# A change to a kernel

A Trainium2 kernel in raw Bass. Each change is traced through the code before it is run; then its result is given, and at the end why.

## The inputs

From the reference program:

~~~python
D_MODEL = 1024
BATCH = 1
SEQ = 512
DEPTH = 2
D_MIX = D_MODEL
GROUP = D_MIX // 4
HEAD_DIM = 64
N_HEADS = GROUP // HEAD_DIM
D_IN = 10 * GROUP
CONV_WIDTH = 31
RET_CHUNK = 128
RET_ROT_THETA = 10000.0
MOBA_BLOCK = 256
MOBA_TOPK = 3
MOBA_QCHUNK = 64
ROPE_THETA = 500000.0
ROT_DIM = HEAD_DIM // 4
POOL_WINDOWS = (2, 4, 8, 16)
POOL_GROUP = GROUP // len(POOL_WINDOWS)
D_FF = -(-8 * D_MODEL // (3 * 256)) * 256
NEG = -1e30
kernel_name = "hybrid_parallel_conv_ret_moba_pool"
_drawn_inputs = setup_inputs
def setup_inputs(seed: int = 0) -> dict:
    key = jax.random.key(seed)
    ks = jax.random.split(key, 24)
    f32 = jnp.float32
    nrm = lambda k, shp, sc: jax.random.normal(k, shp, f32) * sc
    L = DEPTH
    return {
        "x": nrm(ks[0], (BATCH, SEQ, D_MODEL), 1.0),
        "attn_pre_g": 1.0 + nrm(ks[1], (L, D_MODEL), 0.05),
        "w_in": nrm(ks[2], (L, D_MODEL, D_IN), D_MODEL ** -0.5),
        "conv_w": nrm(ks[3], (L, CONV_WIDTH, GROUP), CONV_WIDTH ** -0.5),
        "conv_b": nrm(ks[4], (L, GROUP), 0.02),
        "conv_ln_g": 1.0 + nrm(ks[5], (L, GROUP), 0.05),
        "conv_ln_b": nrm(ks[6], (L, GROUP), 0.02),
        "ret_gn_g": 1.0 + nrm(ks[7], (L, GROUP), 0.05),
        "ret_gn_b": nrm(ks[8], (L, GROUP), 0.02),
        "pool_w": nrm(ks[9], (L, len(POOL_WINDOWS), POOL_GROUP, POOL_GROUP), POOL_GROUP ** -0.5),
        "pool_b": nrm(ks[10], (L, GROUP), 0.02),
        "pool_scale": 1.0 + nrm(ks[11], (L, GROUP), 0.1),
        "w_out": nrm(ks[12], (L, D_MIX, D_MODEL), D_MIX ** -0.5),
        "attn_post_g": 1.0 + nrm(ks[13], (L, D_MODEL), 0.05),
        "ffn_pre_g": 1.0 + nrm(ks[14], (L, D_MODEL), 0.05),
        "w_gate": nrm(ks[15], (L, D_MODEL, D_FF), D_MODEL ** -0.5),
        "w_up": nrm(ks[16], (L, D_MODEL, D_FF), D_MODEL ** -0.5),
        "w_down": nrm(ks[17], (L, D_FF, D_MODEL), D_FF ** -0.5),
        "ffn_post_g": 1.0 + nrm(ks[18], (L, D_MODEL), 0.05),
    }
def setup_inputs(seed=0):
    import zlib
    import numpy as np
    out = dict(_drawn_inputs(seed))
    spreads = {}
    factors = {'conv_ln_b': 4.734, 'ret_gn_b': 5.349, 'pool_b': 2.938}
    for name, (base, spread) in spreads.items():
        noise = np.random.default_rng([zlib.crc32(name.encode()), seed]).standard_normal(out[name].shape)
        drawn = base * np.exp(spread * noise) if base else spread * noise
        out[name] = __import__('jax').numpy.asarray(drawn.astype(out[name].dtype))
    for name, factor in factors.items():
        out[name] = (out[name] * factor).astype(out[name].dtype)
    return out
~~~

## The kernel

This version passes the check below. Parts that the changes do not touch are left out, as marked.

~~~python
import math
from contextlib import ExitStack
import concourse.bass as bass
from concourse import mybir
F32 = mybir.dt.float32
F16 = mybir.dt.float16
BF16 = mybir.dt.bfloat16
I32 = mybir.dt.int32
ALU = mybir.AluOpType
ACT = mybir.ActivationFunctionType
AX_X = mybir.AxisListType.X
P = 128
DM = 1024
S = 512
L = 2
KT = DM // P
HALF = S // 2
NT = S // P
G = DM // 4
HD = 64
NH = G // HD
CW = 31
# ... lines 23 to 25 left out
SLOT = 2048
PARTS = 4
RAW = SLOT // PARTS
NRAW = 8
EARLY = 2 * PARTS
QUADS = 32
W_SCALE = 1024.0
A_SCALE = 32.0
UNSCALE = 1.0 / (W_SCALE * A_SCALE)
# ... lines 35 to 45 left out
SLOTS = DN0 + N_DN
# ... lines 47 to 61 left out
UNIT_AT = {(slot, t): i for i, (slot, tiles) in enumerate(UNITS) for t in tiles}
FIRST_OF = {slot: min(UNIT_AT[slot, t] for t in TILES) for slot in range(SLOTS)}
LAST_OF = {slot: max(UNIT_AT[slot, t] for t in TILES) for slot in range(SLOTS)}
HIDDEN = [(slot - GU0, tiles) for slot, tiles in UNITS if GU0 <= slot < DN0]
HS_AT = ((1, 1), (0, 0), (1, 0), (0, 1))
HS_SUM = (1, 3, 2, 4)
HS_SIGN = (1.0, -1.0, 1.0, 1.0)
HIDDEN_AT = {(f, t): i for i, (f, tiles) in enumerate(HIDDEN) for t in tiles}
PAIR = (0, 2, 6, 4)
assert len(UNIT_AT) == NT * SLOTS
def fast(n):
    return n % SLOTS - GU0 in FAST
QUAD0, BEFORE, holder = [], [], {}
top = 0
for n in range(L * SLOTS):
    if fast(n) and any((top + q) % QUADS == QUADS - 1 for q in (1, 3, 5)):
        top += 1
    places = [(top + q) % QUADS for q in range(7 if fast(n) else 4)]
    QUAD0.append(top)
    BEFORE.append(max([holder[p] for p in places if p in holder], default=-1))
    for p in places:
        holder[p] = n
    top += len(places)
# ... lines 85 to 91 stand in the diff
    for i in range(FIRST_OF[GU0], FIRST_OF[DN0]):
        FREED_BY[l * NU + i] = []
        while n // SLOTS * NU + LAST_OF[BEFORE[n] % SLOTS] <= l * NU + i and BEFORE[n] // SLOTS == n // SLOTS:
            FREED_BY[l * NU + i].append(n)
            n += 1
    REST.append(range(n, min((l + 1) * SLOTS + 4, L * SLOTS)))
TICK0 = []
TICKS = 0
for slot, tiles in UNITS:
    TICK0.append(TICKS)
    TICKS += 2 * KT if slot < OUT0 or GU0 <= slot < DN0 else 4
OUT_TICK = TICK0[FIRST_OF[OUT0]]
GU_TICK = TICK0[FIRST_OF[GU0]]
DN_TICK = TICK0[UNIT_AT[DN0 + N_DN - DN_TAIL, 0]]
AT = [
    {
        ("pre_T", 2): 57, ("pre_T", 3): 58, ("moba_T", 0): 96, ("moba_T", 1): 107, ("moba_stage", 0): 124,
        ("moba_stage", 1): 134, ("moba_T", 2): 150, ("moba_stage", 2): 158, ("moba_stage", 3): 164,
        ("moba_stage", 4): 174, ("moba_stage", 5): 176, ("moba_Y", 0): 179, ("moba_T", 3): 180,
        ("moba_stage", 6): 184, ("conv_T", 0): 186, ("moba_stage", 7): 208, ("ret_T", 0): 211,
        ("conv_Y", 0): 211, ("ret_S", 0): 212, ("ret_O", 0): 217, ("ret_T", 1): 219, ("moba_stage", 8): 221,
        ("ret_S", 1): 225, ("ret_O", 1): 229, ("moba_stage", 9): 258, ("ret_T", 2): 277,
        ("moba_stage", 10): 280, ("ret_S", 2): 280, ("moba_stage", 11): 285, ("moba_Y", 1): 293,
# ... lines 115 to 134 left out
for name, cols in (("cw", 2 * CW), ("cb", 2),
# ... lines 136 to 138 left out
PARX = {}
PARX_COLS = 0
PARX_FROM = (("lng", "lng", 2, 1.0 / RS), ("lng_half", "lng", 2, 0.5 / RS), ("lnb_half", "lnb", 2, 0.5),
             ("gng", "gng", 2, 1.0 / RS), ("pbs", "pb", 2, 1.0))
for name, _, cols, _ in PARX_FROM:
    PARX[name] = PARX_COLS
    PARX_COLS += cols
CST = {}
CST_COLS = 0
for name, cols in (("ident", P), ("tri", P), ("ident16", P // 2),
                   ("neg16", P // 2), ("rqc", NT * NH * 32), ("rqs", NT * NH * 32),
                   ("rkc", NT * NH * 32), ("rks", NT * NH * 32), ("mc", NT * NH * 8), ("ms", NT * NH * 8),
                   ("adj", 2 * 16)):
    CST[name] = CST_COLS
    CST_COLS += cols
def trunk_program(nc, x, weights, params, gains, pool_w, consts, out):
    with ExitStack() as ctx:
        def sb(name, shape, dt=F32):
            return ctx.enter_context(nc.sbuf_tensor(name, shape, dt))
        def sem(name):
            return ctx.enter_context(nc.semaphore(name))
        xs = sb("xs", [P, NT, DM])
        hT = sb("hT", [P, 2, KT, S], F16)
# ... lines 162 to 174 stand in the diff
        par = sb("par", [P, L, PAR_COLS])
        parx = sb("parx", [P, L, PARX_COLS])
        bd = sb("bd", [P, L, 2, P])
        small = sb("small", [P, 172])
        ps = ctx.enter_context(nc.psum_tensor("ps", [P, 8 * 512], F32))
        bank = [ps[:, 512 * i:512 * (i + 1)] for i in range(8)]
        def C(name):
            at = CST[name]
            nxt = min([v for v in CST.values() if v > at] + [CST_COLS])
            return cst[:, at:nxt]
        ident, tri = C("ident"), C("tri")
        ident16, neg16 = C("ident16").bitcast(BF16), C("neg16").bitcast(BF16)
        fT = U[:, :].bitcast(F16).rearrange("p (h f t) -> p h f t", h=2, f=FT)
        def carve(buf, sizes):
            at, got = 0, []
            for n in sizes:
                got.append(buf[:, at:at + n])
                at += n
            return got
        (ycat_w, ubuf_w, rv_w, mv_w, mqk_w, mkT_w, mqT_w, o_w, th_w, state_w) = carve(
            U, [KT * S, 2 * (16 + S), NT * G, NT * G, 2 * 2 * G, 2 * S, 2 * 2 * P, 2 * G, 2 * HALF, 2 * P])
        ycat = ycat_w.bitcast(F16).rearrange("p (h k t) -> p h k t", h=2, k=KT)
        ubuf = ubuf_w.rearrange("p (c t) -> p c t", c=2)
# ... lines 198 to 207 left out
        sm = sm_w.rearrange("p (h t) -> p h t", h=4)
        pr_w, pT_w = gbc[:, 0, :], gbc[:, 1, :]
        pr = pr_w.rearrange("p (b t) -> p b t", b=2)
        pT = pT_w.rearrange("p (b j t) -> p b j t", b=2, j=NT)
        t2_w, t4_w, t8, pooled_w = carve(Z, [2 * (HALF + 14), 2 * (HALF + 12), HALF + 8, 2 * HALF])
        t2 = t2_w.rearrange("p (c t) -> p c t", c=2)
        t4 = t4_w.rearrange("p (c t) -> p c t", c=2)
        pooled = pooled_w.rearrange("p (c t) -> p c t", c=2)
        (rz_w, cn_w, yb_w, m1, m2, hb_w, ca_w, mo_w) = carve(
            E, [2 * HALF, 2 * G, 2 * HALF, 2 * HALF, 2 * HALF, 2 * (CW - 1 + S), 2 * HALF, 2 * G])
        mo = mo_w.rearrange("p (t c) -> p t c", t=2)
        rz = rz_w.rearrange("p (c t) -> p c t", c=2)
        cn = cn_w.rearrange("p (t c) -> p t c", t=2)
        ybuf = yb_w.rearrange("p (c t) -> p c t", c=2)
        hbuf = hb_w.rearrange("p (c t) -> p c t", c=2)
        cacc = ca_w.rearrange("p (c t) -> p c t", c=2)
        state = state_w.rearrange("p (c e) -> p c e", c=2)
        sil = R[:, 0:2 * S].rearrange("p (b t) -> p b t", b=2)
        fbuf = R[:, 2 * S:4 * S].rearrange("p (b t) -> p b t", b=2)
        m_at = 6 * HALF
        xn = [E[:, m_at:m_at + DM], E[:, 4672 - 4 - DM:4672 - 4]]
        h32 = U[:, 6656:6656 + 4 * DM].rearrange("p (i j k t) -> p i j k t", i=2, j=2, k=KT // 2)
# ... lines 230 to 235 stand in the diff
        def half(s):
            return slice(HALF * s, HALF * (s + 1))
        def span(tiles):
            return slice(P * tiles[0], P * (tiles[-1] + 1))
        def tok(t):
            return slice(P * t, P * (t + 1))
        def b256(b):
            return bank[b][:, :].rearrange("p (c t) -> p c t", c=2)
        def b128(b):
            return bank[b][:, :].rearrange("p (c t) -> p c t", c=4)
        def par_col(l, name, c):
            return par[:, l, PAR[name] + c:PAR[name] + c + 1]
        def px(l, name, c):
            return parx[:, l, PARX[name] + c:PARX[name] + c + 1]
        def pair(t):
            return ps[:, 512 * PAIR[t]:512 * (PAIR[t] + 2)]
        ident_in = sem("ident_in")
        gain_in = [sem(f"gain_in{b}") for b in range(2)]
        consts_in = sem("consts_in")
        params_in = sem("params_in")
        maps_in = sem("maps_in")
        x_in = [sem(f"x_in{t}") for t in range(NT)]
        zeros_sb = sem("zeros_sb")
        hi_split = sem("hi_split")
        lo_split = sem("lo_split")
# ... lines 261 to 307 left out
        mq_sb = sem("mq_sb")
        mk_sb = sem("mk_sb")
        mrot = sem("mrot")
        mv_sb = sem("mv_sb")
        mT_ps = sem("mT_ps")
        mkT_sb = sem("mkT_sb")
        mS_ps = sem("mS_ps")
        mM = sem("mM")
        mP = sem("mP")
        mPT_ps = sem("mPT_ps")
        mPT_sb = sem("mPT_sb")
        mPV = sem("mPV")
        mO_sb = sem("mO_sb")
        mY_ps = sem("mY_ps")
        moba_hi = sem("moba_hi")
        moba_y = sem("moba_y")
        sil_done = sem("sil_done")
        f_sb = sem("f_sb")
        f_hi = sem("f_hi")
        f_lo = sem("f_lo")
        dn_half = sem("dn_half")
        h32_in = sem("h32_in")
        h_sum = sem("h_sum")
# ... lines 331 to 336 stand in the diff
        u_sb = sem("u_sb")
        p7_ps = sem("p7_ps")
        v_sb = sem("v_sb")
        c12_ps = sem("c12_ps")
        c22_ps = sem("c22_ps")
        out_ready = sem("out_ready")
        stored = sem("stored")
        raw_in = [sem(f"raw_in{i}") for i in range(NRAW)]
        early_in = [sem(f"early_in{i}") for i in range(EARLY)]
        def unit_no(l, slot, s):
            return l * NU + UNIT_AT[(slot, 2 * s + 1)] + 1
        def tile_no(l, slot, t):
            return l * NU + UNIT_AT[(slot, t)] + 1
        def slot_free(n):
            return l_of(n) * NU + LAST_OF[n % SLOTS] + 1
        def l_of(n):
            return n // SLOTS
        def hs(l, s):
            return 2 * l + s + 1
        def ts(l, t):
            return NT * l + t + 1
        def ths(l, t, h):
            return NH * (NT * l + t) + h + 1
# ... lines 360 to 373 left out
                return two_halves(b), two_halves(b + 2)
            return bank[b][:, :], bank[b + 1][:, :]
        def like_gu(f, buf):
            return buf.rearrange("p (b t) -> p b t", b=2) if f in FAST else buf
        def fast_no(l, f):
            return FAST_NO[l * SLOTS + GU0 + f] + 1
        def quad(n, q, p):
            return ring[:, (QUAD0[n] + q) % QUADS, p, :]
        def quads2(n, q, p):
            at = (QUAD0[n] + q) % QUADS
            return ring[:, at:at + 2, p, :]
        def yno(kind, l, t):
            return NT * (2 * l + (kind == "fpost")) + t
        def xno(kind, l, t):
            return NT * (2 * l + (kind == "fpre")) + t
        def raw_part(i):
            return slice(RAW * i, RAW * (i + 1))
        def raw_home(n):
            if PARTS <= n < PARTS + EARLY:
                e = n - PARTS
                return ycat_w[:, raw_part(e)], early_in[e], 16
            m = n if n < PARTS else n - EARLY
            return raw[:, m % NRAW, :], raw_in[m % NRAW], 16 * (m // NRAW + 1)
# ... lines 397 to 402 stand in the diff
        block = ctx.enter_context(nc.Block())
        @block.sync
        def _(sp):
            def gain_load(g, l):
                sp.dma_start(gbc[:, g % 2, :], gains[l, g, :, :]).then_inc(gain_in[g % 2], 16)
            sp.dma_start(xs[:, 0, :], x[tok(0), :]).then_inc(x_in[0], 16)
            gain_load(1, 0)
            sp.dma_start(ident, consts[:, 0:P]).then_inc(ident_in, 16)
            sp.dma_start(xs[:, 1, :], x[tok(1), :]).then_inc(x_in[1], 16)
            for n in range(PARTS * L * SLOTS):
                l, at = n // (PARTS * SLOTS), n % (PARTS * SLOTS)
                if n == PARTS:
                    sp.dma_start(par[:, :, :], params).then_inc(params_in, 16)
                dst, landed, _ = raw_home(n)
                if n >= NRAW + PARTS + EARLY:
                    sp.wait_ge(lo_split, raw_freed(n - NRAW))
# ... lines 419 to 424 stand in the diff
                if n == 3 * PARTS - 1:
                    sp.dma_start(cst[:, P:], consts[:, P:]).then_inc(consts_in, 16)
                    sp.wait_ge(dve_tick, 1)
                    for i in range(L):
                        for g in range(4):
                            r = slice(HD * (g % 2), HD * (g % 2) + HD)
                            sp.dma_start(bd[r, i, g // 2, r], pool_w[i, g, :, :]).then_inc(maps_in, 16)
                if at == PARTS * (GU0 + 3) - 1:
                    sp.wait_ge(mPT_ps, ths(l, NT - 1, NH - 1))
                    gain_load(0, l)
                    sp.wait_ge(mPV, ths(l, NT - 1, NH - 1))
                    gain_load(3, l)
                if at == PARTS * (GU0 + 20) - 1:
                    sp.wait_ge(x_upd, yno("post", l, NT - 1) + 1)
                    gain_load(2, l)
                    if l + 1 < L:
                        sp.wait_ge(xn_sb, xno("fpre", l, NT - 1) + 1)
                        gain_load(1, l + 1)
            for i in range(2 * NT):
                t, cols = i // 2, slice(512 * (i % 2), 512 * (i % 2 + 1))
                sp.wait_ge(out_ready, i + 1)
                sp.dma_start(out[tok(t), cols], xs[:, t, cols]).then_inc(stored, 16)
            sp.wait_ge(stored, 32 * NT)
        SCALED = L * (len(PARX_FROM) + 1)
        @block.gpsimd
        def _(pool):
            pool.wait_ge(params_in, 16)
            for l in range(L):
                for name, source, cols, scale in PARX_FROM:
                    nc.gpsimd.tensor_scalar(parx[:, l, PARX[name]:PARX[name] + cols],
                                            par[:, l, PAR[source]:PAR[source] + cols], scale, 1.0, ALU.mult,
                                            ALU.mult).then_inc(setup_done, 1)
            for l in range(L):
                cw = par[:, l, PAR["cw"]:PAR["cw"] + 2 * CW]
                nc.gpsimd.tensor_scalar(cw, cw, 0.5 * UNSCALE, 1.0, ALU.mult, ALU.mult).then_inc(setup_done, 1)
            pool.wait_ge(setup_done, SCALED)
            for l in range(L):
# ... lines 462 to 467 stand in the diff
            freed_by = [None] * 8
            def take(b, sem, value):
                if freed_by[b] is not None:
                    pe.wait_ge(*freed_by[b])
                freed_by[b] = (sem, value)
            def split3(dst, w, a, first, last, weights_still, **kw):
                for i, (pw, pa) in enumerate(((0, 0), (0, 1), (1, 0))):
                    st, mv_ = (w[pw], a[pa]) if weights_still else (a[pa], w[pw])
                    ins = mm(dst, st, mv_, start=first and i == 0, stop=last and i == 2, **kw)
                return ins
            def transpose(dst, src):
                return nc.tensor.transpose(dst, src, ident)
            def last_read(l, slot, s):
                if slot >= GU0:
                    return f_sb, fno(l, slot - GU0, 2 * s)
                return {CONV_A: (hb_sb, hs(l, s)), CONV_G: (glu_th, hs(l, s)), RQ: (rot_done, 2 * hs(l, s) - 1),
                        RK: (rot_done, 2 * hs(l, s)), RV: (rv_sb, hs(l, s)), POOL: (pool_u, hs(l, s)),
                        MQ: (mq_sb, hs(l, s)), MK: (mk_sb, hs(l, s)), MV: (mv_sb, hs(l, s)),
                        RG: (ret_g, hs(l, s))}[slot]
            def unit(l, i, between):
                slot, tiles = UNITS[i]
                s, t = tiles[0] // 2, tiles[0]
                between(0)
                by_parts = l == 0 and i == 0
                if FIRST_OF[slot] == i and not by_parts:
                    pe.wait_ge(lo_split, PARTS * (l * SLOTS + slot + 1))
                wide = slot < OUT0 or GU0 <= slot < DN0
                def w(p, k, cols):
# ... lines 496 to 498 left out
                    return quad(n, 2 * k + cols.start // RAW, p)
# ... lines 500 to 502 left out
                if slot < OUT0:
                    b = unit_bank(slot, s)
                    take(b, *last_read(l, slot, s))
                    for c in range(2):
                        for k in range(KT):
# ... lines 508 to 511 left out
                            if by_parts and c == 0 and k % 2 == 0:
                                pe.wait_ge(lo_split, k // 2 + 1)
# ... lines 514 to 520 left out
                elif slot - GU0 in FAST:
                    last = seven_products(l, slot - GU0, lambda part: between(part))
                elif wide:
# ... lines 524 to 535 left out
                else:
# ... lines 537 to 542 left out
                    src = ycat if kind == "post" else fT
                    final = (l, slot, t) == (L - 1, SLOTS - 1, NT - 1)
                    for i, (m, c) in enumerate([(i // 2, i % 2) if final else (i % 2, i // 2) for i in range(4)]):
# ... lines 546 to 551 left out
                        last = split3(bank[PAIR[t] + m][:, :], [w(0, c, cols), w(1, c, cols)],
                                      [src[:, 0, k, tok(t)], src[:, 1, k, tok(t)]], n == 0 and c == 0,
# ... lines 554 to 557 left out
            def seven_products(l, f, between):
# ... lines 559 to 567 left out
                def product(b, q, a, first, last):
                    for k in range(KT // 2):
                        cols = slice(P * k, P * (k + 1))
                        for j, (pw, pa) in enumerate(((0, 0), (0, 1), (1, 0))):
# ... lines 572 to 583 left out
                product(be, Q_X1, hs_(0), True, True)
                between(4)
                pe.wait_ge(p1_copied, i)
                product(bb, Q_X3, hs_(1), False, True).then_inc(p6_ps, 1)
# ... lines 588 to 647 left out
            def to_channels(b, src, done):
                for c in range(2):
                    for t in range(2):
                        last = transpose(b256(b)[:, c, tok(t)], src[:, t, P * c:P * (c + 1)])
# ... lines 652 to 748 left out
            def wake(n):
                for _ in range(n):
# ... lines 751 to 757 left out
            for l in range(L):
                for i in range(NU):
                    unit(l, i, lambda part: small_products(l, TICK0[i] + part))
        @block.scalar
        def _(act):
            A = nc.scalar.activation
            def copy(dst, src, scale=1.0):
                return A(dst, src, ACT.Copy, scale=scale)
            def square_y(kind, l, t):
# ... lines 767 to 772 left out
                A(sink[:, :], pair(t), ACT.Square, scale=UNSCALE * DM ** -0.5,
                  accum_out=ssq[:, t:t + 1]).then_inc(y_sq, 1)
            def square_x(kind, l, t):
# ... lines 776 to 781 left out
                A(pair(t), xs[:, t, :], ACT.Square, scale=DM ** -0.5,
                  accum_out=ssq[:, 4 + t:5 + t]).then_inc(x_sq, 1)
            def h_hi_of(kind, l, t):
# ... lines 785 to 787 left out
                copy(hT[:, 0, :, tok(t)], pair(t).rearrange("p (k t) -> p k t", k=KT),
                     A_SCALE / RN).then_inc(h_hi, 1)
            def hi_of(src, ready, kt, l, s, scale, done):
                act.wait_ge(ready, hs(l, s) * (2 if ready is pool_y32 else 1))
                copy(ycat[:, 0, kt:kt + 2, half(s)], src, scale).then_inc(done, 1)
            th_read, ybuf_read = [], []
            def th_free(reader):
                for sem_, value in th_read:
                    act.wait_ge(sem_, value)
                th_read[:] = [reader]
            def ybuf_free(reader):
                for sem_, value in ybuf_read:
                    act.wait_ge(sem_, value)
# ... lines 801 to 809 left out
            def affine(dst, src, scale, bias):
                return A(dst, src, ACT.Identity, scale=scale, bias=bias)
# ... lines 812 to 844 left out
            def from_unit(l, slot, s, dst, done):
                act.wait_ge(unit_done, unit_no(l, slot, s))
                copy(dst, b256(unit_bank(slot, s)), UNSCALE).then_inc(done, 1)
            def ret_T_copy(l, t):
# ... lines 849 to 851 left out
                copy(rT, b128(4)).then_inc(retT_sb, 1)
            def ret_O_copy(l, t):
# ... lines 854 to 856 left out
                copy(osb[:, t % 2, :], bank[5][:, 0:G]).then_inc(retO_sb, 1)
            def moba_in(l, s, q):
# ... lines 859 to 862 left out
                copy(mqk[:, q, :, :], b256(unit_bank(slot, s)),
                     UNSCALE * (HD ** -0.5 if q == 0 else 1.0)).then_inc(done, 1)
            def m_T_copy(l, t):
# ... lines 866 to 870 left out
                copy(mqT[:, t % 2, :, :], b128(4)[:, 0:2, :]).then_inc(mqT_sb, 1)
                copy(mkT[:, :, tok(t)], b128(4)[:, 2:4, :]).then_inc(mkT_sb, 1)
            def m_exp(l, t, h):
# ... lines 874 to 881 left out
                A(pr[:, h % 2, 0:w], bank[(4, 6)[h % 2]][:, 0:w], ACT.Exp, bias=nms[:, c:c + 1],
                  accum_out=sums[:, c:c + 1]).then_inc(mP, 1)
            def m_PT_copy(l, t, h):
# ... lines 885 to 888 left out
                copy(pT[:, h % 2, 0:t + 1, :], b128(5)[:, 0:t + 1, :]).then_inc(mPT_sb, 1)
# ... lines 890 to 906 left out
            def hidden_hi(l, f, tiles):
                n = fno(l, f, tiles[0])
                act.wait_ge(f_sb, n)
                copy(fT[:, 0, f, span(tiles)], fbuf[:, n % 2, 0:P * len(tiles)]).then_inc(f_hi, 1)
            def h32_copy(l, t):
                act.wait_ge(h_lo, xno("fpre", l, t) + 1)
                copy(h32_by_tile[:, t // 2, :, P * (t % 2):P * (t % 2 + 1)],
                     pair(t).rearrange("p (k t) -> p k t", k=KT), A_SCALE / RN).then_inc(h32_in, 1)
            def hS_hi_of(l, c):
                act.wait_ge(h_sum, 4 * l + HS_SUM[c])
                copy(hS[c][:, 0], h32[:, HS_AT[c][0], HS_AT[c][1]], HS_SIGN[c]).then_inc(hS_hi, 1)
            def p1_copy(l, f):
                i = fast_no(l, f)
                act.wait_ge(p1_ps, i)
                copy(bank[gu_bank(f) + 1][:, 0:HALF], bank[gu_bank(f)][:, 0:HALF]).then_inc(p1_copied, 1)
            def u_copy(l, f):
# ... lines 923 to 926 left out
                copy(u_w, bank[gu_bank(f) + 1][:, 0:HALF]).then_inc(u_sb, 1)
            def v_copy(l, f):
# ... lines 929 to 932 left out
                copy(v_w, bank[gu_bank(f) + 1][:, 0:HALF]).then_inc(v_sb, 1)
# ... lines 934 to 939 left out
            def main_steps(l, i0, i1):
                for i in range(i0, i1):
                    f, _ = HIDDEN[i]
# ... lines 943 to 952 left out
                    split_hi_chunks(new, 3, 4)
                    if f in FAST:
                        v_copy(l, f)
                silu(l, *HIDDEN[i1 - 1])
                split_hi(*FREED_BY[l * NU + FIRST_OF[GU0] + i1 - 1])
                hidden_hi(l, *HIDDEN[i1 - 1])
            def split_hi_chunk(n, part):
                if n >= L * SLOTS:
                    return
                if BEFORE[n] >= 0 and part == 0:
                    act.wait_ge(unit_done, slot_free(BEFORE[n]))
                i = PARTS * n + part
                if not fast(n):
                    src, landed, value = raw_home(i)
                    act.wait_ge(landed, value)
                    copy(quad(n, part, 0), src, W_SCALE).then_inc(hi_split, 1)
                elif part == 0:
                    src, landed, value = raw_home(i)
                    act.wait_ge(landed, value)
                    copy(quad(n, Q_A11, 0), src, W_SCALE).then_inc(hi_split, 1)
                elif part == 1:
                    for j in (1, 2):
                        _, landed, value = raw_home(i + j)
# ... lines 976 to 984 stand in the diff
                        split_hi_chunk(n, part)
            def split_hi_chunks(slots, c0, c1):
                k = PARTS * len(slots)
                for c in range(k * c0 // 4, k * c1 // 4):
                    split_hi_chunk(slots[c // PARTS], c % PARTS)
            square_x("pre", 0, 0)
            square_x("pre", 0, 1)
            split_hi(0)
            h_hi_of("pre", 0, 0)
            h_hi_of("pre", 0, 1)
            split_hi(1, 2)
            act.wait_ge(setup_done, SCALED + L)
            split_hi(3)
            for l in range(L):
                square_x("pre", l, 2)
                square_y("fpost", l - 1, 3)
                square_x("pre", l, 3)
                z = l * SLOTS
                split_hi(z + 4)
                h_hi_of("pre", l, 2)
                moba_in(l, 0, 0)
                h_hi_of("pre", l, 3)
# ... lines 1007 to 1104 left out
            for m in range(2):
# ... lines 1106 to 1108 left out
                A(sink[:, 512 * m:512 * (m + 1)], bank[PAIR[NT - 1] + m][:, :], ACT.Square, scale=UNSCALE * DM ** -0.5,
                  accum_out=ssq[:, NT - 1 + 4 * m:NT + 4 * m]).then_inc(y_sq, 1)
        @block.vector
        def _(dve):
# ... lines 1113 to 1120 left out
            def rsqrt(cols, fill=None):
                xx, tt, yy = rsx[:, cols], rst[:, cols], rsy[:, cols]
                after()
                tick(V.tensor_scalar(yy.bitcast(I32), xx.bitcast(I32), -0.5, RSQRT_MAGIC, ALU.mult, ALU.add))
                for step, c in enumerate((-3.0, -12.0, -768.0)):
                    n = ticks[0]
                    if fill:
                        fill()
                    after(n)
                    if cols.stop - cols.start == 2:
                        for i in (cols.start, cols.start + 1):
                            n = tick(V.tensor_scalar(rst[:, i:i + 1], rsy[:, i:i + 1], rsy[:, i:i + 1],
                                                     rsx[:, i:i + 1], ALU.mult, ALU.mult))
                    else:
                        n = tick(V.tensor_tensor(tt, yy, yy, ALU.mult))
                        if fill:
                            fill()
                        after(n)
                        n = tick(V.tensor_tensor(tt, tt, xx, ALU.mult))
                    if fill:
                        fill()
                    after(n)
                    ins = V.scalar_tensor_tensor(out=yy, in0=tt, scalar=c, in1=yy, op0=ALU.add, op1=ALU.mult)
                    if step < 2:
# ... lines 1145 to 1177 stand in the diff
                elif part == 0:
                    src, at = raw_home(n)[0], [quad(slot, Q_A11, p) for p in range(2)]
# ... lines 1180 to 1186 stand in the diff
            def split_lo(*slots):
                for slot in slots:
                    for part in range(PARTS):
                        split_lo_part(slot, part)
            def split_lo_chunks(slots, c0, c1):
                k = PARTS * len(slots)
                for c in range(k * c0 // 4, k * c1 // 4):
                    split_lo_part(slots[c // PARTS], c % PARTS)
            def h_sums(l):
                dve.wait_ge(h32_in, ts(l, NT - 1))
                i = 4 * l
                V.tensor_tensor(h32[:, 1, 1], h32[:, 1, 1], h32[:, 1, 0], ALU.subtract).then_inc(h_sum, 1)
                dve.wait_ge(h_sum, i + 1)
                V.tensor_tensor(h32[:, 1, 0], h32[:, 0, 0], h32[:, 1, 0], ALU.subtract).then_inc(h_sum, 1)
                dve.wait_ge(h_sum, i + 2)
                V.tensor_tensor(h32[:, 0, 0], h32[:, 0, 0], h32[:, 1, 1], ALU.add).then_inc(h_sum, 1)
                dve.wait_ge(h_sum, i + 3)
                V.tensor_tensor(h32[:, 0, 1], h32[:, 0, 0], h32[:, 0, 1], ALU.subtract).then_inc(h_sum, 1)
            def hS_lo_of(l, c):
                dve.wait_ge(hS_hi, 4 * l + c + 1)
                V.scalar_tensor_tensor(out=hS[c][:, 1], in0=h32[:, HS_AT[c][0], HS_AT[c][1]], scalar=HS_SIGN[c],
                                       in1=hS[c][:, 0], op0=ALU.mult, op1=ALU.subtract).then_inc(hS_lo, 1)
            def c12_add(l, f):
                b = gu_bank(f)
                dve.wait_ge(u_sb, fast_no(l, f))
                V.tensor_tensor(bank[b + 2][:, 0:HALF], bank[b + 3][:, 0:HALF], u_w, ALU.add).then_inc(c12_ps, 1)
            def c22_add(l, f):
                b = gu_bank(f)
                dve.wait_ge(v_sb, fast_no(l, f))
                V.tensor_tensor(bank[b + 3][:, 0:HALF], bank[b + 3][:, 0:HALF], v_w, ALU.add).then_inc(c22_ps, 1)
            def rstd(c, mean_done, other=None):
                v, y, h = nv[:, c:c + 1], ny[:, c:c + 1], nh[:, c % 4:c % 4 + 1]
                dve.wait_ge(*mean_done)
                if other is None:
                    tick(V.tensor_scalar(v, ssq[:, c:c + 1], 1e-6, None, ALU.add))
                else:
                    tick(V.tensor_scalar(v, ssq[:, c:c + 1], ssq[:, other:other + 1], 1e-6, ALU.add, ALU.add))
                after()
                tick(V.tensor_scalar(y.bitcast(I32), v.bitcast(I32), -0.5, RSQRT_MAGIC, ALU.mult, ALU.add))
# ... lines 1226 to 1228 left out
                tick(V.scalar_tensor_tensor(out=h, in0=h, scalar=-10.0 / 3.0, in1=h, op0=ALU.add, op1=ALU.mult))
                after()
                tick(V.scalar_tensor_tensor(out=y, in0=h, scalar=5.0, in1=y, op0=ALU.add, op1=ALU.mult))
# ... lines 1232 to 1234 left out
                tick(V.scalar_tensor_tensor(out=y, in0=h, scalar=-64.0 / 3.0, in1=y, op0=ALU.add, op1=ALU.mult))
                after()
                return y
            def norm_y(kind, l, t):
# ... lines 1239 to 1250 left out
                V.scalar_tensor_tensor(out=xs[:, t, :], in0=pair(t), scalar=UNSCALE / RN, in1=xs[:, t, :],
                                       op0=ALU.mult, op1=ALU.add).then_inc(x_upd, 1)
            def norm_out(t):
# ... lines 1254 to 1258 left out
                for m in range(2):
                    cols = slice(512 * m, 512 * (m + 1))
                    src = bank[PAIR[t] + m][:, :]
                    at = tick(V.scalar_tensor_tensor(out=src, in0=src, scalar=r, in1=gbc[:, 0, cols], op0=ALU.mult,
                                                     op1=ALU.mult))
                    after(at)
                    V.scalar_tensor_tensor(out=xs[:, t, cols], in0=src, scalar=UNSCALE / RN, in1=xs[:, t, cols],
                                           op0=ALU.mult, op1=ALU.add).then_inc(out_ready, 1)
# ... lines 1267 to 1287 left out
            def lo_of(src, ready, kt, l, s, scale, done):
                dve.wait_ge(ready, hs(l, s))
                V.scalar_tensor_tensor(out=ycat[:, 1, kt:kt + 2, half(s)], in0=src, scalar=scale,
                                       in1=ycat[:, 0, kt:kt + 2, half(s)], op0=ALU.mult,
                                       op1=ALU.subtract).then_inc(done, 1)
            def glu(l, s):
                dve.wait_ge(unit_done, unit_no(l, CONV_A, s))
                dve.wait_ge(glu_th, hs(l, s))
                at = CW - 1 + HALF * s
                V.scalar_tensor_tensor(out=hbuf[:, :, at:at + HALF], in0=th, scalar=1.0,
                                       in1=b256(unit_bank(CONV_A, s)), op0=ALU.add,
# ... lines 1299 to 1301 left out
            def conv(l, s, n):
# ... lines 1303 to 1309 left out
                for i in range(taps_done[(l, s)], min(taps_done[(l, s)] + n, 2 * CW)):
                    k, c = i // 2, i % 2
                    src = hbuf[:, c, HALF * s + k:HALF * s + k + HALF]
                    w = par_col(l, "cw", 2 * k + c)
                    if k == 0:
                        ins = V.tensor_scalar(cacc[:, c, :], src, w, par_col(l, "cb", c), ALU.mult, ALU.add)
                    else:
                        after(tap_tick[c])
                        ins = V.scalar_tensor_tensor(out=cacc[:, c, :], in0=src, scalar=w,
                                                     in1=cacc[:, c, :], op0=ALU.mult, op1=ALU.add)
                    if i == 2 * CW - 1:
# ... lines 1321 to 1327 left out
            def conv_norm(l, s, fill=None):
# ... lines 1329 to 1336 left out
                tick(V.tensor_scalar(rsx[:, 8:10], cmv.rearrange("p (t v) -> p t v", v=2)[:, :, 1], 1e-5, None,
                                     ALU.add))
# ... lines 1339 to 1345 left out
            def conv_out(l, s):
                dve.wait_ge(conv_th, 2 * hs(l, s))
                dve.wait_ge(conv_z, 2 * hs(l, s))
                V.scalar_tensor_tensor(out=ybuf, in0=th, scalar=1.0, in1=ybuf, op0=ALU.add,
                                       op1=ALU.mult).then_inc(conv_y32, 1)
            scratch_read = []
            def rotate(out_, u, cos, sin, n, w):
                ma = m1[:, 0:2 * n * w].rearrange("p (a h d) -> p a h d", a=n, h=2)
                mb = m2[:, 0:2 * n * w].rearrange("p (a h d) -> p a h d", a=n, h=2)
                for sem_, value in scratch_read:
                    dve.wait_ge(sem_, value)
# ... lines 1357 to 1361 left out
                return V.tensor_tensor(out_, ma, mb, ALU.add)
# ... lines 1363 to 1398 left out
            def ret_state(l, t):
# ... lines 1400 to 1404 left out
                for i in range(2):
                    r = slice(HD * i, HD * i + HD)
                    ins = V.tensor_tensor(state[r, :, r], state[r, :, r], b128(6)[r, 0:2, r], ALU.add)
# ... lines 1408 to 1411 left out
            def ret_norm(l, s, fill=None):
# ... lines 1413 to 1421 left out
                tick(V.tensor_scalar(rsx[:, 0:8], mvr.rearrange("p (i v) -> p i v", v=2)[:, :, 1], 1e-5, None,
                                     ALU.add))
# ... lines 1424 to 1430 left out
            def gate(l, s):
# ... lines 1432 to 1434 left out
                V.scalar_tensor_tensor(out=gt, in0=th, scalar=1.0, in1=b256(unit_bank(RG, s)), op0=ALU.add,
# ... lines 1436 to 1440 left out
            def pool_windows(l, s):
# ... lines 1442 to 1447 left out
                tick(V.tensor_tensor(t2, ubuf[:, :, at - 14:at + HALF], ubuf[:, :, at - 15:at + HALF - 1],
                                     ALU.add))
                after()
                tick(V.tensor_tensor(t4, t2[:, :, 2:], t2[:, :, 0:HALF + 12], ALU.add))
                after()
                tick(V.tensor_tensor(t8, t4[:, 1, 4:], t4[:, 1, 0:HALF + 8], ALU.add))
# ... lines 1454 to 1456 left out
                tick(V.tensor_tensor(w16[hi_, :], t8[hi_, 8:], t8[hi_, 0:HALF], ALU.add))
# ... lines 1458 to 1464 left out
                for i, (r, c, v) in enumerate(sums_):
# ... lines 1466 to 1479 left out
            def m_norm(l, t):
# ... lines 1481 to 1483 left out
                tick(V.reciprocal(rinv[:, c:c + NH], sums[:, c:c + NH]))
# ... lines 1485 to 1513 left out
            def main_steps(l, i0, i1):
                for i in range(i0, i1):
                    f, _ = HIDDEN[i]
# ... lines 1517 to 1538 left out
            tick(V.memset(hbuf[:, :, 0:CW - 1], 0.0))
# ... lines 1540 to 1543 left out
            for part in range(1, PARTS):
                split_lo_part(0, part)
# ... lines 1546 to 1549 left out
            for l in range(L):
# ... lines 1551 to 1589 left out
                conv(l, 0, 2 * CW)
# ... lines 1591 to 1640 left out
                conv(l, 1, 2 * CW)
# ... lines 1642 to 1690 left out
def constants():
# ... lines 1692 to 1716 left out
    for g, w in enumerate(WINDOWS):
# ... lines 1718 to 1721 left out
def kernel(x, attn_pre_g, w_in, conv_w, conv_b, conv_ln_g, conv_ln_b, ret_gn_g, ret_gn_b, pool_w, pool_b,
           pool_scale, w_out, attn_post_g, ffn_pre_g, w_gate, w_up, w_down, ffn_post_g):
    import numpy as np
    import concourse.bacc as bacc
    from concourse.bass_utils import run_bass_kernel_spmd
    w_in, w_out, w_gate, w_up, w_down = map(np.asarray, (w_in, w_out, w_gate, w_up, w_down))
    weights = np.empty((L, SLOTS, P, SLOT), np.float32)
    by_col = w_in.reshape(L, KT, P, N_IN, G)
    for slot, blk in BLOCK_OF.items():
        weights[:, slot] = by_col[:, :, :, blk].transpose(0, 2, 1, 3).reshape(L, P, SLOT)
    out_k = [k + c for k in (4, 0, 2, 6) for c in range(2)]
    weights[:, OUT0:GU0] = w_out.reshape(L, KT, P, DM)[:, out_k].reshape(L, N_OUT, 2, P, DM).transpose(
        0, 1, 3, 2, 4).reshape(L, N_OUT, P, SLOT)
    gu = np.stack([w_gate.reshape(L, KT, P, FT, P), w_up.reshape(L, KT, P, FT, P)], axis=4)
    weights[:, GU0:DN0] = gu.transpose(0, 3, 2, 1, 4, 5).reshape(L, N_GU, P, SLOT)
    weights[:, DN0:] = w_down.reshape(L, N_DN, 2, P, DM).transpose(0, 1, 3, 2, 4).reshape(L, N_DN, P, SLOT)
    for f in FAST:
        by_k = weights[:, GU0 + f].reshape(L, P, 2, KT // 2, 2, P)
        quads = np.stack([by_k[:, :, 0, :, 0], by_k[:, :, 0, :, 1], by_k[:, :, 1, :, 1], by_k[:, :, 1, :, 0]], axis=2)
        weights[:, GU0 + f] = quads.reshape(L, P, SLOT)
    weights = np.ascontiguousarray(weights.reshape(L * SLOTS, P, PARTS, RAW).transpose(0, 2, 1, 3)).reshape(
        L * SLOTS * PARTS, P, RAW)
    params = np.empty((P, L, PAR_COLS), np.float32)
    gains = np.empty((L, 4, P, DM), np.float32)
    for g, a in enumerate((attn_post_g, attn_pre_g, ffn_post_g, ffn_pre_g)):
        gains[:, g] = np.asarray(a)[:, None, :]
    for name, a in (("cw", conv_w), ("cb", conv_b), ("lng", conv_ln_g), ("lnb", conv_ln_b),
                    ("gng", ret_gn_g), ("gnb", ret_gn_b), ("pb", pool_b), ("ps", pool_scale)):
        a = np.asarray(a).reshape(L, -1, P)
        params[:, :, PAR[name]:PAR[name] + a.shape[1]] = a.transpose(2, 0, 1)
# ... lines 1752 to 1758 stand in the diff
    trunk_program(nc, *aps, out)
    got = run_bass_kernel_spmd(nc, [{f"{n}_dram": a for n, a in arrays.items()}], core_ids=[0])
    return got.results[0]["out_dram"].reshape(1, S, DM)
~~~

## The check

Each version is built for the chip and then run in the instruction-level simulator with its race detector on. The run must end, and the outputs must be finite and agree with the reference within bounds. A version can fail by a data race, a semaphore race, a deadlock, NaN or inf, wrong values, a read of memory that it has not written, or a refusal by the build. The simulator fills memory that was never written with NaN and refuses most reads of bytes that still belong to an earlier tile. The race detector takes semaphore waits and drains, with what follows from them, as order. Queue order serves between TensorE's matmuls and transposes, except in the row-tile case below; on another engine it does not order a compute instruction's write after an earlier compute instruction's read, whatever the distance. It also counts as data races, when nothing orders them, two engines on one PSUM bank and 32-partition quadrant, reads included; two matmuls from different row tiles of one tiling mode into one bank and quadrant; and two Pool instructions in which different Q7 cores both read or both write the same 16 partitions, the cores being counted from each operand's start partition. A wait on an engine's compute instruction covers its earlier compute instructions. Most reads of SBUF or PSUM bytes last written under another tensor's name are refused, padding included.

## Change 1, to the kernel above

~~~diff
--- before.py
+++ after.py
@@ -85,7 +85,7 @@
 FAST_SLOTS = [n for n in range(L * SLOTS) if fast(n)]
 FAST_NO = {n: i for i, n in enumerate(FAST_SLOTS)}
 Q_A11, Q_B22, Q_B21, Q_X1, Q_X2, Q_X3, Q_X4 = range(7)
-FREES = ((0, 1, 2, 3), (0, 0, 1, 1))
+FREES = ((0, 1, 2, 3), (0, 2, 1, 1))
 FREED_BY, REST = {}, []
 for l in range(L):
     n = l * SLOTS + GU0 + 6
@@ -162,13 +162,11 @@
         R = sb("R", [P, 2048])
         Z = sb("Z", [P, 2 * (HALF + 14) + 2 * (HALF + 12) + HALF + 8 + 2 * HALF])
         gbc = sb("gbc", [P, 2, DM])
-        sink = sb("sink", [P, DM], BF16)
         gt_w = sb("gt", [P, 2 * HALF])
         gt = gt_w[:, :].rearrange("p (c t) -> p c t", c=2)
         zeros = gt_w[:, :].bitcast(F16)
-        raw = sb("raw", [P, NRAW, RAW])
+        raw = sb("raw", [P, NRAW + 4, RAW])
         ring = sb("ring", [P, QUADS, 2, RAW], F16)
-        xsum = sb("xsum", [P, 4, RAW])
         U = sb("U", [P, FT * S])
         E = sb("E", [P, 4672])
         cst = sb("cst", [P, CST_COLS])
@@ -230,6 +228,7 @@
         h32_by_tile = U[:, 6656:6656 + 4 * DM].rearrange("p (i k t) -> p i k t", i=2, k=KT)
         hS = [w.bitcast(F16).rearrange("p (h k t) -> p h k t", h=2, k=KT // 2)
               for w in (E[:, 0:DM], xn[0], xn[1], Z[:, 0:DM])]
+        sink = hb_w[:, CW - 1:CW - 1 + DM // 2].bitcast(BF16)
         u_w, v_w = gt_w[:, 0:HALF], gt_w[:, HALF:2 * HALF]
         (rsx, rst, rsy, nmr, nms, sums, rinv, bst, mvr, cst_st, cmv, ssq, nv, ny, nh) = carve(
             small, [10, 10, 10, 10, 8, 8, 8, 48, 16, 12, 4, 8, 8, 8, 4])
@@ -331,6 +330,9 @@
         hS_hi = sem("hS_hi")
         hS_lo = sem("hS_lo")
         x_sum = sem("x_sum")
+        x2_in = [sem(f"x2_in{i}") for i in range(2)]
+        x1_sum = [sem(f"x1_sum{i}") for i in range(2)]
+        x2_sum = [sem(f"x2_sum{i}") for i in range(2)]
         p1_ps = sem("p1_ps")
         p1_copied = sem("p1_copied")
         p6_ps = sem("p6_ps")
@@ -397,6 +399,12 @@
         def raw_pair(n):
             at = (n - EARLY) % NRAW
             return raw[:, at:at + 2, :]
+        def x12_home(n):
+            a = (PARTS * n - EARLY) % NRAW // PARTS
+            return PARTS * a + 1, NRAW + a
+        def x12_pair(n):
+            x1, x2 = x12_home(n)
+            return raw[:, x1:x2 + 1:x2 - x1, :]
         def raw_freed(n):
             slot, part = n // PARTS, n % PARTS
             return PARTS * slot + FREES[fast(slot)][part] + 1
@@ -419,6 +427,11 @@
                 elif n >= NRAW + EARLY:
                     sp.wait_ge(lo_split, raw_freed(n - NRAW - EARLY))
                 sp.dma_start(dst, weights[n, :, :]).then_inc(landed, 16)
+                if n % PARTS == 1 and fast(n // PARTS):
+                    i = FAST_NO[n // PARTS]
+                    if i >= 2:
+                        sp.wait_ge(lo_split, PARTS * FAST_SLOTS[i - 2] + 3)
+                    sp.dma_start(raw[:, x12_home(n // PARTS)[1], :], weights[n, :, :]).then_inc(x2_in[i % 2], 16)
                 if n == 2 * PARTS - 1:
                     for t in range(2, NT):
                         sp.dma_start(xs[:, t, :], x[tok(t), :]).then_inc(x_in[t], 16)
@@ -462,6 +475,15 @@
                 pbs = parx[:, l, PARX["pbs"]:PARX["pbs"] + 2]
                 nc.gpsimd.tensor_tensor(pbs, pbs, par[:, l, PAR["ps"]:PAR["ps"] + 2],
                                         ALU.mult).then_inc(setup_done, 1)
+            for i, n in enumerate(FAST_SLOTS):
+                x1, x2 = x12_home(n)
+                _, landed, value = raw_home(PARTS * n + 1)
+                pool.wait_ge(landed, value)
+                nc.gpsimd.dma_start(raw[:, x1, :], weights[PARTS * n, :, :],
+                                    accum_op=ALU.add).then_inc(x1_sum[i % 2], 16)
+                pool.wait_ge(x2_in[i % 2], 16 * (i // 2 + 1))
+                nc.gpsimd.dma_start(raw[:, x2, :], weights[PARTS * n + 2, :, :],
+                                    accum_op=ALU.add).then_inc(x2_sum[i % 2], 16)
         @block.tensor
         def _(pe):
             mm = nc.tensor.matmul
@@ -976,9 +998,13 @@
                         act.wait_ge(landed, value)
                     copy(quads2(n, Q_B22, 0), raw_pair(i + 1), W_SCALE).then_inc(hi_split, 1)
                 else:
-                    act.wait_ge(x_sum, 3 * FAST_NO[n] + (1 if part == 2 else 3))
-                    copy(quads2(n, Q_X1 if part == 2 else Q_X3, 0), xsum[:, 2 * part - 4:2 * part - 2, :],
-                         W_SCALE).then_inc(hi_split, 1)
+                    if part == 2:
+                        for sums in (x1_sum, x2_sum):
+                            act.wait_ge(sums[FAST_NO[n] % 2], 16 * (FAST_NO[n] // 2 + 1))
+                    else:
+                        act.wait_ge(x_sum, 2 * FAST_NO[n] + 2)
+                    copy(quads2(n, Q_X1 if part == 2 else Q_X3, 0),
+                         x12_pair(n) if part == 2 else raw[:, NRAW + 2:NRAW + 4, :], W_SCALE).then_inc(hi_split, 1)
             def split_hi(*slots):
                 for n in slots:
                     for part in range(PARTS):
@@ -1145,33 +1171,27 @@
                         tick(ins)
                 return ins
             def weight_sums(n, step):
-                base, i = PARTS * n, 3 * FAST_NO[n]
+                base, i = PARTS * n, FAST_NO[n]
                 r = (base - EARLY) % NRAW
-                if i and step < 2:
-                    dve.wait_ge(lo_split, PARTS * FAST_SLOTS[i // 3 - 1] + 3 + step)
+                _, landed, value = raw_home(base + 2 + step)
+                dve.wait_ge(landed, value)
                 if step == 0:
-                    for part in range(3):
-                        _, landed, value = raw_home(base + part)
-                        dve.wait_ge(landed, value)
-                    V.tensor_tensor(xsum[:, 0:2, :], raw[:, r:r + 2, :], raw[:, r + 1:r + 3, :],
+                    if i:
+                        dve.wait_ge(lo_split, PARTS * FAST_SLOTS[i - 1] + 4)
+                    dve.wait_ge(x1_sum[i % 2], 16 * (i // 2 + 1))
+                    V.tensor_tensor(raw[:, NRAW + 2, :], raw[:, r + 1, :], raw[:, r + 2, :], ALU.add).then_inc(x_sum, 1)
+                else:
+                    dve.wait_ge(x_sum, 2 * i + 1)
+                    V.tensor_tensor(raw[:, NRAW + 3, :], raw[:, NRAW + 2, :], raw[:, r + 3, :],
                                     ALU.add).then_inc(x_sum, 1)
-                elif step == 1:
-                    dve.wait_ge(x_sum, i + 1)
-                    V.tensor_tensor(xsum[:, 2, :], xsum[:, 0, :], raw[:, r + 2, :], ALU.add).then_inc(x_sum, 1)
-                else:
-                    _, landed, value = raw_home(base + 3)
-                    dve.wait_ge(landed, value)
-                    dve.wait_ge(x_sum, i + 2)
-                    V.tensor_tensor(xsum[:, 3, :], xsum[:, 2, :], raw[:, r + 3, :], ALU.add).then_inc(x_sum, 1)
             def split_lo_part(slot, part):
                 if slot >= L * SLOTS:
                     return
                 n = PARTS * slot + part
-                if fast(slot) and part == 0:
+                if fast(slot) and part == 1:
                     weight_sums(slot, 0)
+                if fast(slot) and part == 2:
                     weight_sums(slot, 1)
-                if fast(slot) and part == 1:
-                    weight_sums(slot, 2)
                 dve.wait_ge(hi_split, n + 1)
                 if not fast(slot):
                     src, at = raw_home(n)[0], [quad(slot, part, p) for p in range(2)]
@@ -1180,7 +1200,7 @@
                 elif part == 1:
                     src, at = raw_pair(n + 1), [quads2(slot, Q_B22, p) for p in range(2)]
                 else:
-                    src = xsum[:, 2 * part - 4:2 * part - 2, :]
+                    src = x12_pair(slot) if part == 2 else raw[:, NRAW + 2:NRAW + 4, :]
                     at = [quads2(slot, Q_X1 if part == 2 else Q_X3, p) for p in range(2)]
                 V.scalar_tensor_tensor(out=at[1], in0=src, scalar=W_SCALE, in1=at[0], op0=ALU.mult,
                                        op1=ALU.subtract).then_inc(lo_split, 1)
@@ -1752,7 +1772,7 @@
     arrays = {"x": np.ascontiguousarray(np.asarray(x).reshape(S, DM)),
               "weights": weights, "params": params, "gains": gains,
               "pool_w": np.ascontiguousarray(pool_w), "consts": constants()}
-    nc = bacc.Bacc("TRN2", target_bir_lowering=False, num_devices=1, dynamic_dma_scratch_size=256)
+    nc = bacc.Bacc("TRN2", target_bir_lowering=False, num_devices=1, dynamic_dma_scratch_size=1024)
     aps = [nc.dram_tensor(f"{n}_dram", a.shape, mybir.dt.from_np(a.dtype), kind="ExternalInput").ap()
            for n, a in arrays.items()]
     out = nc.dram_tensor("out_dram", (S, DM), F32, kind="ExternalOutput").ap()
~~~

### Trace

1. The hunks in order.
- `FREES` for fast slots goes from (0,0,1,1) to (0,2,1,1).
- `sink` [P,1024] BF16 and `xsum` [P,4,512] are dropped; `raw` grows from 8 to 12 rows. `sink` becomes a view of `hb_w` columns 30 to 541.
- New semaphores: `x2_in`, `x1_sum`, `x2_sum`, two of each.
- `x12_home` and `x12_pair` are added.
- SP issues one more load per fast slot, into row 8 or 9.
- Pool issues two accumulating DMAs per fast slot.
- ScalarE's parts 2 and 3, VectorE's `weight_sums` and `split_lo_part` change sources and waits.
- The DMA scratch goes from 256 to 1024.

2. Space. Removed per partition: `sink` 2048 bytes and `xsum` 8192. Added: 4 rows of 2048 = 8192, and 768 of scratch if it is counted per partition. The net is -1280 bytes, so space does not grow. Semaphores grow by six; the total is in omitted lines, against the 256 on the core, of which some are reserved.

3. Row numbers. `EARLY` = 8, `NRAW` = 8. For slot n >= 3, part 0 has m = 4n-8, row (4n-8)%8, which is 0 or 4. `a` is 0 or 1, so x1 = 1 or 5 and x2 = 8 or 9. `raw[:, x1:x2+1:x2-x1, :]` gives 1:9:7, rows 1 and 8, and 5:10:4, rows 5 and 9. Both are two rows, and no row beyond 11 is used.

4. What is summed? The host order of parts is A11, B(0,1), B22, B(1,0). x1 = row r+1 + part 0 = w1+w0. The old `xsum[0]` was `raw[r]+raw[r+1]` = w0+w1. x2 = w1+w2, and old `xsum[1]` = w1+w2. Old `xsum[2]` = `xsum[0]+raw[r+2]` = w0+w1+w2; the new row 10 is x1+w2. Row 11 is row 10 + w3, the same. Values agree.

5. Does anything still need w1 raw after it is overwritten? Part 1 for a fast slot reads `raw_pair(i + 1)` on ScalarE with i = 4n+1, thus rows r+2 and r+3; VectorE reads `raw_pair(n + 1)`, the same. Part 0 reads row r. No reader of bare w1 remains, and x2 takes a second load of w1.

6. Order of x1's accumulate against the load of w1: `pool.wait_ge(landed, value)` with the full count 16*(m//8+1). Is the value unambiguous, with the next load on `raw_in[r+1]`? That load is n+8, gated by `lo_split, raw_freed(n)`; for part 1 that is `FREES` 2, giving PARTS*slot+3, hence after VectorE has split part 2. VectorE part 2 waits `hi_split` for part 2, and ScalarE waited x1_sum and x2_sum at full value. So w1's row is reloaded only after both sums landed and both engines read it. VectorE's step 1 reads only rows 10 and r+3, and step 0, the reader of r+1, precedes split part 2 on VectorE; the lo_split increment covers earlier instructions.

7. The other rows. Row r+2 (part 2) freed at `FREES` 1, thus lo_split 4*slot+2. Step 0 reads row r+2 and now runs in part 2, after part 1's lo_split increment. Does the freeing precede that read? The new call is `if fast(slot) and part == 2: weight_sums(slot, 1)` and part 1 calls step 0. So step 0 runs before part 1's split, which is covered. Step 1 reads row r+3 and runs before part 2's split, that is, after lo_split 4*slot+2. Row r+3 is part 3, `FREES` 1, raw_freed = 4*slot+2. The load of n+8 part 3 may therefore be released before step 1's read.

8. Is that load held by another wait? SP is in order: load 4(n+2)+3 is issued after loads of parts 0, 1, 2 of slot n+2. The gate for part 1 is `raw_freed` of slot n's part 1 = 4*slot+3, reached after VectorE's part 2, which follows step 1. So the part-3 load comes behind an SP wait on lo_split >= 4*slot+3, and step 1 precedes that on VectorE. The suspicion closes: part 1's FREES of 2 gates parts 2 and 3 too. If the slot two later is not fast, its part 1 still has n-8 in the fast slot, so the same gate holds.

9. SP's x2 load. For FAST_NO i it goes into row 8 or 9 by `a`, i.e. by slot parity, while `x2_in[i % 2]` goes by FAST_NO and the wait is `PARTS * FAST_SLOTS[i - 2] + 3`. With fast slots not alternating in parity, consecutive fast slots i-1 and i might share row a. The wait on i-2 would then not protect i-1's row. `FAST` itself is in left-out lines. Suppose slots n and n+2 are consecutive fast ones: the SP has already passed the wait for load 4(n+2)+1, which needs lo_split 4n+3, i.e. slot n's part 2 done. Generally slot n' >= n+2 with the same parity has at its part 1 load a wait on the row's previous user n'-2 >= n, at a value not below 4n+3. So row 8 is always free. Closed. `x2_in` semaphore reuse: i-2 fully split implies its sum landed.

10. Deadlock by SP order: the added wait is on slot i-2's part 2, at least two slots back, and is implied by the wait just passed. No new cycle from it. Pool needs loads of parts 1 and x2 only; its DMAs read DRAM. VectorE's step 0 in part 1 waits part 2's landed load and x1_sum, all independent of later VectorE work except earlier frees. Step 1 waits part 3's load; part 3's load of slot n waits lo_split of slot n-2. Early loads are covered by the same argument.

11. Does Pool's `x1_sum[i % 2]` confuse i and i+2? Accumulate i+2 waits on w1 of slot i+2, whose load needed slot i+2's row predecessor split, a slot no earlier than i, and past part 2 if it is slot i. That split follows ScalarE's waits on both sums of i. VectorE's x1_sum wait of i precedes too. The count is 16 per DMA, and by these waits two DMAs are never in flight on one of these semaphores.

12. Rows 10 and 11. Step 0 writes row 10 after `lo_split >= PARTS*prev + 4`, i.e. VectorE's previous part 3; that followed ScalarE's copy through `hi_split`. Step 1 writes row 11, after x_sum 2i+1, itself behind that wait. ScalarE's part 3 waits 2i+2. VectorE's part 3 reads rows 10 and 11 after `hi_split`, behind ScalarE's x_sum wait. Part 2 on VectorE reads x12 behind ScalarE's waits for both sums. `hi_split` for part 1 no longer depends on x_sum. Does VectorE step 0, waiting before part 1's hi_split, block anything ScalarE needs? ScalarE part 2 waits only DMA, part 3 waits step 1, which waits VectorE's part 1. ScalarE's main loop order is partly left out, but the dependency direction is ScalarE part k to VectorE part k, with x_sum available before VectorE part 2 as against before part 1 earlier.

13. That last shift deserves a test: ScalarE part 3 now needs VectorE to have passed part 1 of that slot. ScalarE calls `split_hi(*FREED_BY[...])` at the end of a step, in full, while VectorE's matching step splits the same slots in omitted lines. Formerly part 3 needed step 2, called inside VectorE's part 1 before hi_split part 1; now step 1, inside part 2 and before `dve.wait_ge(hi_split, n + 1)`. Within the split itself, VectorE's reaching part 2 needs ScalarE's hi_split of part 1 only, and no later ScalarE work. However, with `split_hi_chunks(new, 3, 4)` before `v_copy`, ScalarE could hold at part 3 while VectorE is still before part 2, waiting at `c22_add` on `v_sb`. Which chunks VectorE has issued by then stands in left-out lines 1517 to 1538; nothing printed shows a cycle.

14. `sink` in `hb_w`. Columns 30 to 541 are hbuf channel 0's whole data range (hbuf row width is 30+512 = 542). 512 fp32 columns hold 1024 bf16. The zero pad 0 to 29 is spared, and channel 1's pad at 542 to 571 too. Writers: `square_y` and the closing loop's squares write `sink` on ScalarE and `glu` writes hbuf on VectorE. `square_y("fpost", l-1, 3)` runs at the start of layer l, ahead of ScalarE's CONV_G tanh, on which `glu` waits; `dve.wait_ge(glu_th, hs(l, s))` orders it.

15. In layer l, `square_y("post")` comes after OUT products, which need conv's ycat; conv's reads of hbuf end before `conv_sb`. Chain: conv taps, `conv_sb`, PE's `conv_T` ahead of the OUT products, unit_done, ScalarE's wait. Ordered. E overlaps: hS uses E[0:1024] and `xn[0]` at m_at = 1536 to 2559, `xn[1]` at 3644 to 4667. hb_w starts at 512+512+512+3*512... = rz 512, cn 512, yb 512, m1 512, m2 512: 2560, so columns 2590 to 3101. `xn[0]` ends at 2560, `xn[1]` starts at 3644. No overlap. Cross-name reads do not arise, since `sink` and hbuf are both views of the one tensor E.

16. Operand legality. GpSimd is the engine the Trainium skill gives for accumulate during DMA; destinations are fp32 SBUF rows, the source fp32 DRAM, no cast. The skill warns that nothing holds an accumulate's bytes against another access, so the earlier DMA's full semaphore is required; both accumulates have it. The strided `raw` slice is a legal free-dimension step. The scratch of 1024 is larger than before for new Pool DMAs; a 128-partition row of 2048 bytes yields few descriptors per engine.

17. Pool setup. The accumulates sit after the setup multiplies, and their waits on `landed` do not hold up setup. The Pool wait value for a slot in raw rows could be passed by a later increment only after sums, per step 6. Pool's FIFO stays in FAST_SLOTS order, matching SP.

18. Weighing: the riskiest new access is the reload of row r+3 against step 1's late read, closed by part 1's `FREES` value of 2 in SP's order. The residual risks are the omitted VectorE interleave of step 13 and builder treatment of the accumulating DMAs. The forecast is that the version passes.

Verdict before the run: it passes the check (chance of passing: 75 in 100).

### Result

The version passed the check. It also gave the right result on a Trainium2 chip.

## Why change 1 passed

A near version failed with a semaphore race:

~~~text
SemaphoreRace: Pool (I-925) increments semaphore 188:x12_sum from 32 to 48 and is not ordered after Activation (I-10242)'s wait for it >= 32, which can be met by Pool (I-921) (incremented it to 16), Pool (I-923) (incremented it to 32) and also by Pool (I-923) (incremented it to 32) and this update: on hardware the wait may pass after either.
~~~

From that version to this one:

~~~diff
--- before.py
+++ after.py
@@ -332,5 +332,6 @@
         x_sum = sem("x_sum")
         x2_in = [sem(f"x2_in{i}") for i in range(2)]
-        x12_sum = sem("x12_sum")
+        x1_sum = [sem(f"x1_sum{i}") for i in range(2)]
+        x2_sum = [sem(f"x2_sum{i}") for i in range(2)]
         p1_ps = sem("p1_ps")
         p1_copied = sem("p1_copied")
@@ -479,8 +480,9 @@
                 _, landed, value = raw_home(PARTS * n + 1)
                 pool.wait_ge(landed, value)
-                nc.gpsimd.dma_start(raw[:, x1, :], weights[PARTS * n, :, :], accum_op=ALU.add).then_inc(x12_sum, 16)
+                nc.gpsimd.dma_start(raw[:, x1, :], weights[PARTS * n, :, :],
+                                    accum_op=ALU.add).then_inc(x1_sum[i % 2], 16)
                 pool.wait_ge(x2_in[i % 2], 16 * (i // 2 + 1))
                 nc.gpsimd.dma_start(raw[:, x2, :], weights[PARTS * n + 2, :, :],
-                                    accum_op=ALU.add).then_inc(x12_sum, 16)
+                                    accum_op=ALU.add).then_inc(x2_sum[i % 2], 16)
         @block.tensor
         def _(pe):
@@ -998,5 +1000,6 @@
                 else:
                     if part == 2:
-                        act.wait_ge(x12_sum, 32 * (FAST_NO[n] + 1))
+                        for sums in (x1_sum, x2_sum):
+                            act.wait_ge(sums[FAST_NO[n] % 2], 16 * (FAST_NO[n] // 2 + 1))
                     else:
                         act.wait_ge(x_sum, 2 * FAST_NO[n] + 2)
@@ -1176,5 +1179,5 @@
                     if i:
                         dve.wait_ge(lo_split, PARTS * FAST_SLOTS[i - 1] + 4)
-                    dve.wait_ge(x12_sum, 32 * (i + 1))
+                    dve.wait_ge(x1_sum[i % 2], 16 * (i // 2 + 1))
                     V.tensor_tensor(raw[:, NRAW + 2, :], raw[:, r + 1, :], raw[:, r + 2, :], ALU.add).then_inc(x_sum, 1)
                 else:
~~~

The easiest place to break was the completion count of Pool's accumulating DMAs. Pool issues the pair for the next fast slot as soon as `landed` and `x2_in` allow, so sums of neighbouring fast slots can be in flight together.

In the near version all of them raised one `x12_sum`, and ScalarE waited for `32 * (FAST_NO[n] + 1)`, which is 32 for the first slot. The message says that this wait can be met by I-921 and I-923, or by I-923 with I-925. I-921 and I-923 are likely x1 and x2 of the first fast slot, and I-925 x1 of the next. The second mix passes the wait before I-921 has landed. The Trainium skill's DMA page states the rule: with two DMAs in flight on one semaphore, a wait for the earlier one's count can pass before that DMA has fully landed.

The passing version uses `x1_sum[i % 2]` and `x2_sum[i % 2]`, so a semaphore is shared only by every second fast slot, the closest being i and i+2. Before x1 of i+2 is issued, its w1 load must land. That load waits for `lo_split` at the row's previous user, which is slot i or later. If it is slot i, `FREES` 2 makes the value 4*slot+3, behind ScalarE's waits on both sums and VectorE's on x1. The x2 load also waits on `lo_split` for `PARTS * FAST_SLOTS[i - 2] + 3`, where the code's `i` is the later of the two slots.

The trace in hindsight. The forecast was right. Step 11 decided it, resting on step 6: the increment for i+2, the next on its semaphore, comes behind the waits for i; in the near version the next one on `x12_sum`, I-925, did not.

Step 12 is false in "`hi_split` for part 1 no longer depends on x_sum": ScalarE's part 1 waited only on `landed` before too; parts 2 and 3 held the `x_sum` waits. Step 15's sum "512+512+512+3*512" gives 3072; `hb_w` starts at 5*512 = 2560, the value the step then uses. Step 7 first says that step 0 "now runs in part 2"; the printed call is in part 1, as the step then finds. None of these changes the finding.

Step 13 rested on left-out VectorE lines, and step 14 on ScalarE's left-out tanh and remaining `square_y` calls. The run that ended and passed the check settles both in the simulator, and step 18's doubt about the accumulating DMAs; the separate chip run gave the right result.

To carry over. When a change adds DMAs that can be in flight together, check for each wait on their semaphore whether a later DMA's increment is ordered neither after that wait nor after the increments that the wait counts; alternating semaphores serve only if the DMA two uses later is held behind the earlier use's waits or behind the increments they count.
